# A change to a kernel

A Trainium2 kernel in Tile. Each change is traced through the code before it is run; then its result is given, and at the end why.

## The inputs

From the reference program:

~~~python
D_MODEL = 1024
BATCH = 1
SEQ = 512
DEPTH = 1
MIX_WIDTH = D_MODEL
ATTN_WIDTH = D_MODEL // 2
CONV_WIDTH = MIX_WIDTH - ATTN_WIDTH
HEAD_DIM = 64
N_HEADS = ATTN_WIDTH // HEAD_DIM
ROT_DIM = HEAD_DIM // 4
ROPE_THETA = 500000.0
MOBA_BLOCK = 256
MOBA_TOP_K = 3
Q_CHUNK = 64
CONV_WIDTH_K = 31
D_FF = 4 * D_MODEL
EPS = 1e-6
IN_COLS = 3 * ATTN_WIDTH + 2 * CONV_WIDTH
kernel_name = "hybrid_moba_conformer_parallel_heads"
_drawn_inputs = setup_inputs
def setup_inputs(seed: int = 0) -> dict:
    key = jax.random.key(seed)
    ks = jax.random.split(key, 16)
    f32 = jnp.float32
    L = DEPTH
    nrm = lambda k, shape, fan: jax.random.normal(k, shape, f32) * fan ** -0.5
    return {
        "x": jax.random.normal(ks[0], (BATCH, SEQ, D_MODEL), f32),
        "g_mix_norm": 1.0 + 0.02 * jax.random.normal(ks[1], (L, D_MODEL), f32),
        "w_in": nrm(ks[2], (L, D_MODEL, IN_COLS), D_MODEL),
        "b_glu": 0.02 * jax.random.normal(ks[3], (L, 2 * CONV_WIDTH), f32),
        "w_dw": nrm(ks[4], (L, CONV_WIDTH_K, 1, CONV_WIDTH), CONV_WIDTH_K),
        "b_dw": 0.02 * jax.random.normal(ks[5], (L, CONV_WIDTH), f32),
        "g_conv_ln": 1.0 + 0.02 * jax.random.normal(ks[6], (L, CONV_WIDTH), f32),
        "b_conv_ln": 0.02 * jax.random.normal(ks[7], (L, CONV_WIDTH), f32),
        "w_out": nrm(ks[8], (L, MIX_WIDTH, D_MODEL), MIX_WIDTH),
        "g_mlp_norm": 1.0 + 0.02 * jax.random.normal(ks[9], (L, D_MODEL), f32),
        "w_mlp_in": nrm(ks[10], (L, D_MODEL, D_FF), D_MODEL),
        "w_mlp_out": nrm(ks[11], (L, D_FF, D_MODEL), D_FF),
        "g_final": 1.0 + 0.02 * jax.random.normal(ks[12], (D_MODEL,), f32),
    }
def setup_inputs(seed=0):
    import zlib
    import numpy as np
    out = dict(_drawn_inputs(seed))
    spreads = {}
    factors = {'g_mix_norm': 5.251,
     'b_glu': 17.136,
     'b_dw': 13.095,
     'g_conv_ln': 58.118,
     'b_conv_ln': 22.66,
     'g_mlp_norm': 10.697,
     'g_final': 23.416}
    for name, (base, spread) in spreads.items():
        noise = np.random.default_rng([zlib.crc32(name.encode()), seed]).standard_normal(out[name].shape)
        drawn = base * np.exp(spread * noise) if base else spread * noise
        out[name] = __import__('jax').numpy.asarray(drawn.astype(out[name].dtype))
    for name, factor in factors.items():
        out[name] = (out[name] * factor).astype(out[name].dtype)
    return out
~~~

## The kernel

This version passes the check below.

~~~python
from collections import deque
from contextlib import ExitStack
import numpy as np
import concourse.bass as bass
import concourse.tile as tile
from concourse import mybir
from concourse._compat import with_exitstack
F32 = mybir.dt.float32
FR = mybir.dt.float32r
AF = mybir.ActivationFunctionType
OP = mybir.AluOpType
AX = mybir.AxisListType
P = 128
D = 1024
S = 512
NT = S // P
KD = D // P
AW = 512
CW = 512
NH = 8
HD = 64
HALF = 8
DFF = 4096
TAPS = 31
EPS = 1e-6
MASKED = -(2.0 ** 127)
POOL_BLOCKS = (0, 2)
CHUNK = 8
LAG = 3
PSTEP = 384
PCOLS = 1664
WARM = 24
C_BG = 0
C_BDW = 8
C_GLN = 12
C_BLN = 16
C_WDW = 20
C_COS = C_WDW + 4 * TAPS
C_SIN = C_COS + NT * HALF
C_G = C_SIN + NT * HALF
C_END = C_G + KD
@with_exitstack
def hybrid_layer(ctx: ExitStack, tc: tile.TileContext, x, pack, w_in, w_out, g_mlp, w1, w2, g_fin, out):
    nc = tc.nc
    perm = ctx.enter_context(tc.tile_pool(name="perm", bufs=1))
    psum = ctx.enter_context(tc.tile_pool(name="psum", bufs=8, space=bass.MemoryType.PSUM))
    ctx.enter_context(tc.manual_schedule())
    def acc(name):
        return psum.tile([P, 512], F32, tag="ps", name=name)
    def bank(name):
        return psum.tile([P, 512], F32, tag="ps", name=name)
    def f32(ap):
        return ap.bitcast(F32)
    def stat(name):
        return perm.tile([P, 1], F32, tag="st", name=name, bufs=32)
    def colblock(w, c):
        return w[:, c * P:(c + 1) * P].rearrange("(a p) b -> p a b", p=P)
    def rowpair(w, k, c0):
        return w[k * P:(k + 2) * P, c0:c0 + 512].rearrange("(a p) b -> p a b", p=P)
    srcs = []
    for i in range(4):
        srcs += [colblock(w_in, 16 + i), colblock(w_in, 12 + i)]
    for w in range(3):
        srcs += [rowpair(w_in, k, w * AW) for k in range(0, KD, 2)]
    for k0 in (0, 4):
        for hf in range(2):
            srcs += [rowpair(w_out, k, hf * 512) for k in (k0, k0 + 2)]
    for c in range(DFF // P // CHUNK):
        srcs += [colblock(w1, c * CHUNK + b) for b in range(CHUNK)]
        for hf in range(2):
            srcs += [rowpair(w2, c * CHUNK + k, hf * 512) for k in range(0, CHUNK, 2)]
    raws, parts = {}, {}
    RAW, SPL = 4, 3
    def load_unit():
        n = len(raws)
        if n < len(srcs):
            raw = perm.tile([P, 1024], F32, tag="raw", name=f"raw{n}", bufs=RAW)
            nc.sync.dma_start(raw.rearrange("p (a b) -> p a b", a=srcs[n].shape[1]), srcs[n])
            raws[n] = raw
    def split_unit(hi_eng=None):
        n = len(parts)
        if n < len(srcs):
            hi = perm.tile([P, 1024], FR, tag="wh", name=f"wh{n}", bufs=SPL)
            lo = perm.tile([P, 1024], FR, tag="wl", name=f"wl{n}", bufs=SPL)
            if hi_eng is nc.vector:
                nc.vector.tensor_copy(hi, raws[n])
            else:
                nc.scalar.copy(hi, raws[n])
            nc.vector.tensor_sub(lo, raws[n], f32(hi))
            a = srcs[n].shape[1]
            parts[n] = (hi.rearrange("p (a b) -> p a b", a=a), lo.rearrange("p (a b) -> p a b", a=a))
            load_unit()
    def resident_unit(hi, lo):
        n = len(parts)
        raw = raws[n].rearrange("p (a b) -> p a b", a=srcs[n].shape[1])
        nc.scalar.copy(hi, raw)
        nc.vector.tensor_sub(lo, raw, f32(hi))
        parts[n] = None
        nunit[0] += 1
        load_unit()
    nunit = [0]
    def unit(ahead=2):
        n = nunit[0]
        nunit[0] += 1
        while len(parts) < min(n + 1 + ahead, len(srcs)):
            split_unit()
        return parts[n]
    bgq = {"dve": deque(), "pool": deque()}
    credit = {"dve": 0.0, "pool": 0.0}
    share = {"dve": 0.6, "pool": 0.97}
    def background(us):
        for e, q in bgq.items():
            credit[e] += us * share[e]
            while q and credit[e] >= q[0][0]:
                cost, fn = q.popleft()
                credit[e] -= cost
                fn()
            if not q:
                credit[e] = min(credit[e], 0.0)
    def mm3(ps, sh, sl, mh, ml, first, last):
        nc.tensor.matmul(ps, sh, mh, start=first, stop=False)
        nc.tensor.matmul(ps, sh, ml, start=False, stop=False)
        nc.tensor.matmul(ps, sl, mh, start=False, stop=last)
        background(3 * mh.shape[-1] / 2400)
    xt = [perm.tile([P, D], F32, tag="x", name=f"x{t}", bufs=NT) for t in range(NT)]
    pk = perm.tile([P, C_END], F32, name="pk")
    for t in range(2):
        nc.sync.dma_start(xt[t], x[t * P:(t + 1) * P, :])
    nc.sync.dma_start(pk, pack)
    load_unit()
    load_unit()
    for t in range(2, NT):
        nc.sync.dma_start(xt[t], x[t * P:(t + 1) * P, :])
    load_unit()
    load_unit()
    mhalf = perm.tile([P, 1], F32, name="mhalf")
    nc.gpsimd.memset(mhalf, -0.5)
    ident = perm.tile([P, P], F32, name="ident")
    nc.gpsimd.memset(ident, 1.0)
    nc.gpsimd.affine_select(ident, ident, pattern=[[-1, P]], base=0, channel_multiplier=1,
                            compare_op=OP.is_equal, fill=0.0)
    warm = bank("warm")
    for _ in range(WARM):
        nc.tensor.transpose(warm[:, 0:P], ident, ident)
    identr = perm.tile([P, P], FR, name="identr")
    nc.vector.tensor_copy(identr, ident)
    maskf = perm.tile([P, P], F32, name="maskf")
    nc.gpsimd.memset(maskf, 0.0)
    nc.gpsimd.affine_select(maskf, maskf, pattern=[[-1, P]], base=0, channel_multiplier=1,
                            compare_op=OP.is_ge, fill=MASKED)
    maskr = perm.tile([P, P], FR, name="maskr")
    nc.vector.tensor_copy(maskr, maskf)
    def rsqrt_of(ssq, scale, add, name):
        ms = stat(f"ms_{name}")
        nc.gpsimd.tensor_scalar(ms, ssq, scale, add, op0=OP.mult, op1=OP.add)
        r = stat(f"r_{name}")
        nc.gpsimd.tensor_tensor(r, ms, mhalf, op=OP.pow)
        return r
    phA = ExitStack()
    pa = phA.enter_context(tc.tile_pool(name="pa", bufs=1))
    xh = perm.tile([P, KD, S], FR, tag="xh", name="xh")
    xl = perm.tile([P, KD, S], FR, tag="xl", name="xl")
    def norm1(t):
        xn = pa.tile([P, D], F32, tag="ptah", name=f"xn{t}", bufs=2)
        ssq = stat(f"ssq{t}")
        nc.scalar.activation(xn, xt[t], AF.Square, accum_out=ssq)
        r = rsqrt_of(ssq, 1.0 / D, EPS, f"n1{t}")
        nc.vector.tensor_scalar(xn, xt[t], r, None, op0=OP.mult)
        return xn
    KORD = (0, 2, 4, 6, 1, 3, 5, 7)
    def transpose_half(xns, hf):
        banks = [acc(f"tx{hf}{b}") for b in range(4)]
        for s in range(2):
            for c in KORD:
                nc.tensor.transpose(banks[c // 2][:, (c % 2) * 256 + s * P:(c % 2) * 256 + (s + 1) * P],
                                    xns[s][:, c * P:(c + 1) * P], ident)
        for c in KORD:
            tp = banks[c // 2][:, (c % 2) * 256:(c % 2 + 1) * 256]
            g = pk[:, C_G + c:C_G + c + 1]
            h, l = xh[:, c, hf * 256:(hf + 1) * 256], xl[:, c, hf * 256:(hf + 1) * 256]
            nc.scalar.activation(h, tp, AF.Copy, scale=g)
            nc.vector.scalar_tensor_tensor(l, tp, g, f32(h), op0=OP.mult, op1=OP.subtract)
    def block(ps, w, mh, ml, cols=slice(0, S)):
        for n, k in enumerate(KORD):
            mm3(ps[:, cols], w[0][:, k], w[1][:, k], mh[:, k, cols], ml[:, k, cols], n == 0, n == KD - 1)
    H0, H1 = slice(0, S // 2), slice(S // 2, S)
    xns = [norm1(0), norm1(1)]
    split_unit()
    transpose_half(xns, 0)
    split_unit()
    xns = [norm1(2), norm1(3)]
    hins, accs = {}, {}
    def wtap(i, j):
        c = C_WDW + i * TAPS + j
        return pk[:, c:c + 1]
    def conv_dve(i, j):
        if j == 0:
            nc.vector.tensor_scalar(accs[i], hins[i][:, 0:S], wtap(i, 0), pk[:, C_BDW + i:C_BDW + i + 1],
                                    op0=OP.mult, op1=OP.add)
        else:
            nc.vector.scalar_tensor_tensor(accs[i], hins[i][:, j:j + S], wtap(i, j), accs[i],
                                           op0=OP.mult, op1=OP.add)
    def conv_pool(i, j):
        if j == 0:
            nc.gpsimd.tensor_scalar(accs[i], hins[i][:, 0:S], wtap(i, 0), pk[:, C_BDW + i:C_BDW + i + 1],
                                    op0=OP.mult, op1=OP.add)
        else:
            tmp = pa.tile([P, S], F32, tag="ctmp", name=f"ct{i}_{j}", bufs=3)
            nc.scalar.activation(tmp, hins[i][:, j:j + S], AF.Copy, scale=wtap(i, j))
            nc.gpsimd.tensor_tensor(accs[i], accs[i], tmp, op=OP.add)
    def glu(i, zg, za):
        sg = pa.tile([P, S], F32, tag="sg", name=f"sg{i}", bufs=1)
        nc.scalar.activation(sg, zg, AF.Sigmoid, bias=pk[:, C_BG + 4 + i:C_BG + 5 + i])
        hin = pa.tile([P, TAPS - 1 + S], F32, tag="hin", name=f"hin{i}", bufs=4)
        nc.gpsimd.memset(hin[:, 0:TAPS - 1], 0.0)
        nc.vector.scalar_tensor_tensor(hin[:, TAPS - 1:], za, pk[:, C_BG + i:C_BG + i + 1], sg,
                                       op0=OP.add, op1=OP.mult)
        hins[i] = hin
        accs[i] = pa.tile([P, S], F32, tag="acc", name=f"acc{i}", bufs=4)
        e, fn, cost = ("pool", conv_pool, 1.33) if i in POOL_BLOCKS else ("dve", conv_dve, 0.67)
        for j in range(TAPS):
            bgq[e].append((cost, lambda i=i, j=j: fn(i, j)))
    z = [bank(f"u{n}") for n in range(3)]
    w = [unit(0), unit(1)]
    block(z[0], w[0], xh, xl, H0)
    block(z[1], w[1], xh, xl, H0)
    transpose_half(xns, 1)
    w.append(unit(0))
    block(z[2], w[2], xh, xl, H0)
    for n in range(3):
        block(z[n], w[n], xh, xl, H1)
        if n == 1:
            glu(0, z[0], z[1])
            split_unit()
    for n in range(3, 8):
        zn = bank(f"u{n}")
        block(zn, unit(), xh, xl)
        z.append(zn)
        if n % 2:
            glu(n // 2, z[n - 1], z[n])
    qTh = pa.tile([P, 4, S], FR, name="qTh")
    qTl = pa.tile([P, 4, S], FR, name="qTl")
    kTh = pa.tile([P, 4, S], FR, name="kTh")
    kTl = pa.tile([P, 4, S], FR, name="kTl")
    vh = pa.tile([P, NT, AW], FR, name="vh")
    vl = pa.tile([P, NT, AW], FR, name="vl")
    def kmajor(banks, mh, ml, k, w, kk, first, last):
        for t in range(NT):
            ts = slice(t * P, (t + 1) * P)
            mm3(banks[t], mh[:, k, ts], ml[:, k, ts], w[0][:, kk], w[1][:, kk], first, last)
    def rope(nm, t, ps):
        qf = pa.tile([P, AW], F32, tag="pr", name=f"{nm}f{t}", bufs=LAG + 1)
        nc.scalar.activation(qf, ps, AF.Copy, scale=HD ** -0.5 if nm == "q" else 1.0)
        qv = qf.rearrange("p (h d) -> p h d", h=NH)
        cos = pk[:, C_COS + t * HALF:C_COS + (t + 1) * HALF].unsqueeze(1).to_broadcast([P, NH, HALF])
        sin = pk[:, C_SIN + t * HALF:C_SIN + (t + 1) * HALF].unsqueeze(1).to_broadcast([P, NH, HALF])
        rt = pa.tile([P, 4, NH, HALF], F32, tag="rope", name=f"rp{nm}{t}", bufs=1)
        x1, x2 = qv[:, :, 0:HALF], qv[:, :, HALF:2 * HALF]
        nc.vector.tensor_tensor(rt[:, 0], x1, cos, op=OP.mult)
        nc.vector.tensor_tensor(rt[:, 1], x2, sin, op=OP.mult)
        nc.vector.tensor_tensor(rt[:, 2], x2, cos, op=OP.mult)
        nc.vector.tensor_tensor(rt[:, 3], x1, sin, op=OP.mult)
        nc.vector.tensor_tensor(x1, rt[:, 0], rt[:, 1], op=OP.subtract)
        nc.vector.tensor_tensor(x2, rt[:, 2], rt[:, 3], op=OP.add)
        return qf
    def rope_transpose(nm, t, qf):
        tp = bank(f"tp{nm}{t}")
        for p in range(4):
            nc.tensor.transpose(tp[:, p * P:(p + 1) * P], qf[:, p * P:(p + 1) * P], ident)
        h, l = (qTh, qTl) if nm == "q" else (kTh, kTl)
        tv = tp.rearrange("p (a b) -> p a b", a=4)
        hs, ls = h[:, :, t * P:(t + 1) * P], l[:, :, t * P:(t + 1) * P]
        nc.scalar.copy(hs, tv)
        nc.vector.tensor_sub(ls, tv, f32(hs))
    def project(nm, late):
        banks = [acc(f"{nm}{t}") for t in range(NT)]
        for kp in range(0, KD, 2):
            w = unit()
            for kk in range(2):
                kmajor(banks, xh, xl, kp + kk, w, kk, kp + kk == 0, kp + kk == KD - 1)
                if late:
                    late.popleft()()
        return banks
    def roped(nm, banks):
        qfs = [rope(nm, t, banks[t]) for t in range(NT)]
        return deque(lambda t=t: rope_transpose(nm, t, qfs[t]) for t in range(NT))
    share["dve"] = 0.7
    qb = project("q", deque())
    share["dve"] = 0.42
    kb = project("k", roped("q", qb))
    late = roped("k", kb)
    share["dve"] = 0.2
    vb = [acc(f"v{t}") for t in range(NT)]
    for kp in range(0, KD, 2):
        w = unit(1) if kp < 2 else None
        for kk in range(2):
            k = kp + kk
            if kp < 2:
                kmajor(vb, xh, xl, k, w, kk, k == 0, False)
                late.popleft()()
                late.popleft()()
    slots = [(h, qt) for h in range(NH) for qt in range(NT)]
    scored, probs, pT, tps = {}, {}, {}, {}
    def scores(h, qt):
        p, r0 = h // 2, (h % 2) * HD
        rows = slice(r0, r0 + HD)
        n = (qt + 1) * P
        qs = slice(qt * P, (qt + 1) * P)
        sp = bank(f"s{h}{qt}")
        qh, ql = qTh[rows, p, qs], qTl[rows, p, qs]
        kh, kl = kTh[rows, p, 0:n], kTl[rows, p, 0:n]
        nc.tensor.matmul(sp[:, 0:n], qh, kh, start=True, stop=False)
        nc.tensor.matmul(sp[:, 0:n], qh, kl, start=False, stop=False)
        nc.tensor.matmul(sp[:, 0:n], ql, kh, start=False, stop=False)
        nc.tensor.matmul(sp[:, qs], identr, maskr, start=False, stop=True)
        nm = stat(f"nm{h}{qt}")
        scored[h, qt] = sp, nm
    def row_max(h, qt):
        n = (qt + 1) * P
        sp, nm = scored[h, qt]
        nc.vector.tensor_reduce(nm, sp[:, 0:n], AX.X, OP.max, negate=True)
    def exponentials(h, qt):
        n = (qt + 1) * P
        sp, nm = scored.pop((h, qt))
        pr = pa.tile([P, S], F32, tag="pr", name=f"pr{h}{qt}", bufs=LAG + 1)
        sm = stat(f"sm{h}{qt}")
        nc.scalar.activation(pr[:, 0:n], sp[:, 0:n], AF.Exp, bias=nm, accum_out=sm)
        probs[h, qt] = pr, sm
    def normalise(h, qt):
        n = (qt + 1) * P
        pr, sm = probs[h, qt]
        rs = stat(f"rs{h}{qt}")
        nc.vector.reciprocal(rs, sm)
        nc.gpsimd.tensor_scalar(pr[:, 0:n], pr[:, 0:n], rs, 1.0, op0=OP.mult, op1=OP.mult)
    def prob_transpose(h, qt):
        pr, _ = probs.pop((h, qt))
        tp = bank(f"pt{h}{qt}")
        for j in range(qt + 1):
            nc.tensor.transpose(tp[:, j * P:(j + 1) * P], pr[:, j * P:(j + 1) * P], ident)
        tps[h, qt] = tp
    def key_tiles(pt, qt):
        back = 256 if qt == 3 else 0
        c0 = qt * P - back
        v = pt[:, c0:c0 + PSTEP * (qt + 1)].rearrange("p (a b) -> p a b", b=PSTEP)
        return v[:, :, back:back + P]
    def prob_high(h, qt):
        tp = tps[h, qt]
        if qt == 0:
            pT[h] = [pa.tile([P, PCOLS], FR, tag="ptah", name=f"ph{h}", bufs=2),
                     pa.tile([P, PCOLS], FR, tag="ptal", name=f"pl{h}", bufs=2)]
        nc.scalar.copy(key_tiles(pT[h][0], qt), tp[:, 0:(qt + 1) * P].rearrange("p (a b) -> p a b", b=P))
    def prob_low(h, qt):
        ph, pl = pT[h]
        tv = tps.pop((h, qt))[:, 0:(qt + 1) * P].rearrange("p (a b) -> p a b", b=P)
        nc.vector.tensor_sub(key_tiles(pl, qt), tv, f32(key_tiles(ph, qt)))
    mix, outs = {}, {}
    def values(h):
        p = h // 2
        ph, pl = pT.pop(h)
        op = bank(f"o{h}")
        outs[h] = op
        cs = slice(p * P, (p + 1) * P)
        for j in range(NT):
            q0 = j * P
            seen = slice(PSTEP * j + q0, PSTEP * j + S)
            mm3(op[:, q0:], vh[:, j, cs], vl[:, j, cs], ph[:, seen], pl[:, seen], j == 0, j == NT - 1)
    def mix_high(h):
        rows = slice((h % 2) * HD, (h % 2 + 1) * HD)
        nc.scalar.copy(mix["h"][rows, h // 2], outs[h][rows])
    def mix_low(h):
        p, rows = h // 2, slice((h % 2) * HD, (h % 2 + 1) * HD)
        op = outs.pop(h)
        nc.vector.tensor_sub(mix["l"][rows, p], op[rows], f32(mix["h"][rows, p]))
    ys = {}
    cps, cbs, lnr, yT = {}, {}, {}, {}
    def ln_transpose(t):
        cps[t] = acc(f"cp{t}")
        for i in range(4):
            nc.tensor.transpose(cps[t][:, i * P:(i + 1) * P], accs[i][:, t * P:(t + 1) * P], ident)
    def ln_stats(t):
        st = perm.tile([P, 6], F32, tag="bn", name=f"bn{t}", bufs=2)
        nc.vector.bn_stats(st, cps[t])
        mv = perm.tile([P, 2], F32, tag="mv", name=f"mv{t}", bufs=2)
        nc.vector.bn_aggr(mv, st)
        lnr[t] = mv, rsqrt_of(mv[:, 1:2], 1.0, EPS, f"ln{t}")
    def ln_scale(t):
        mv, r = lnr.pop(t)
        ys[t] = pa.tile([P, CW], F32, tag="hin", name=f"y{t}", bufs=4)
        nc.vector.tensor_scalar(ys[t], cps.pop(t), mv[:, 0:1], r, op0=OP.subtract, op1=OP.mult)
    def ln_back(i):
        cbs[i] = bank(f"cb{i}")
        for t in range(NT):
            nc.tensor.transpose(cbs[i][:, t * P:(t + 1) * P], ys[t][:, i * P:(i + 1) * P], ident)
    def ln_store(i):
        yT[i] = pa.tile([P, S], F32, tag="acc", name=f"yT{i}", bufs=4)
        nc.scalar.copy(yT[i], cbs.pop(i))
    def swish(i):
        nc.scalar.activation(yT[i], yT[i], AF.Silu, bias=pk[:, C_BLN + i:C_BLN + i + 1],
                             scale=pk[:, C_GLN + i:C_GLN + i + 1])
        nc.vector.tensor_copy(mix["h"][:, 4 + i], yT[i])
        nc.vector.tensor_sub(mix["l"][:, 4 + i], yT[i], f32(mix["h"][:, 4 + i]))
    events = []
    def at(place, fn, *args):
        events.append((place, len(events), fn, args))
    U = {}
    def take(n):
        U[n] = unit(0)
    def vmm(k, t):
        w, ts = U[17 + (k - 2) // 2], slice(t * P, (t + 1) * P)
        mm3(vb[t], xh[:, k, ts], xl[:, k, ts], w[0][:, k % 2], w[1][:, k % 2], False, k == KD - 1)
    def v_store(t):
        nc.scalar.copy(vh[:, t], vb[t])
        nc.vector.tensor_sub(vl[:, t], vb[t], f32(vh[:, t]))
    def mix_tiles():
        mix["h"] = perm.tile([P, KD, S], FR, tag="xh", name="mixh")
        mix["l"] = perm.tile([P, KD, S], FR, tag="xl", name="mixl")
    y0, y1 = {}, {}
    def omm(y, t, k, w, kk):
        if t not in y:
            y[t] = acc(f"y0{t}") if y is y0 else bank(f"y1{t}")
        ts = slice(t * P, (t + 1) * P)
        mm3(y[t], mix["h"][:, k, ts], mix["l"][:, k, ts], U[w][0][:, kk], U[w][1][:, kk], k == 0, False)
    def tap(e):
        if bgq[e]:
            bgq[e].popleft()[1]()
    NS = len(slots)
    for i, s in enumerate(slots):
        at(i, scores, *s)
        at(i + 0.2, row_max, *s)
        at(i + 0.6, exponentials, *s)
        at(i + 1.25, normalise, *s)
        at(i + LAG + 0.15, prob_transpose, *s)
        at(i + LAG + 0.4, prob_high, *s)
        at(i + LAG + 0.55, prob_low, *s)
    at(0, take, 17)
    at(0.7, split_unit)
    at(0.7, take, 18)
    at(3.2, split_unit)
    at(3.2, take, 19)
    for j in range(24):
        at(0.3 + j / 3, vmm, 2 + j // 4, j % 4)
    share["dve"] = share["pool"] = 0.0
    for i in range(10):
        at(i + 0.7, tap, "dve")
        at(i + 0.3, tap, "pool")
    at(7.9, mix_tiles)
    for t in range(NT):
        at(8.1 + 0.4 * t, v_store, t)
    for n, place in ((20, 5.7), (21, 8.7), (22, 10.7), (23, 29.5)):
        at(place, split_unit)
        at(place, take, n)
    for j in range(4):
        at(9.8 + j, ln_transpose, j)
        at(10.1 + j, ln_stats, j)
        at(11 + j, ln_scale, j)
        at(14.3 + j, ln_back, j)
        at(14.8 + j, ln_store, j)
    for h in range(NH):
        p = max(10.2, 4 * h + 8.3)
        at(p, values, h)
        at(p + 0.9, mix_high, h)
        at(p + 1.1, mix_low, h)
    for k in range(3):
        for j, d in enumerate((0.4, 1.4, 2.7, 3.4)):
            at(8 * k + 14 + d, omm, y0, j, k, 20 + k // 2, k % 2)
    for t, place in enumerate((34.5, 35.5, 37, 38)):
        for k in range(3):
            at(place + 0.2 * k, omm, y1, t, k, 22 + k // 2, k % 2)
    for i in range(4):
        at(34.5 + i / 2, swish, i)
    for t in range(NT):
        at(39 + t / 4, omm, y0, t, 3, 21, 1)
        at(40 + t / 4, omm, y1, t, 3, 23, 1)
    events.sort(key=lambda e: e[:2])
    for _, _, fn, args in events:
        fn(*args)
    phA.close()
    pm = ctx.enter_context(tc.tile_pool(name="pm", bufs=1, reuse_waits="tile"))
    gml = perm.tile([P, D], F32, tag="gbc", name="gmlpbc", bufs=1)
    nc.scalar.dma_start(gml, bass.AP(tensor=g_mlp.tensor, offset=g_mlp.offset, ap=[[0, P], [1, D]]))
    c0 = {}
    def half_ssq(t, name):
        hn = pm.tile([P, D], F32, tag="ostage", name=f"{name}{t}", bufs=2)
        ssq = stat(f"ssq0{name}{t}")
        nc.scalar.activation(hn[:, 0:512], xt[t][:, 0:512], AF.Square, accum_out=ssq)
        c0[t] = stat(f"c0{name}{t}")
        nc.gpsimd.tensor_scalar(c0[t], ssq, 1.0 / D, EPS, op0=OP.mult, op1=OP.add)
    def norm(t, g, name, done=None):
        hn = pm.tile([P, D], F32, tag="ostage", name=f"{name}n{t}", bufs=2)
        ssq = stat(f"ssq1{name}{t}")
        nc.scalar.activation(hn[:, 512:], xt[t][:, 512:], AF.Square, accum_out=ssq)
        r = rsqrt_of(ssq, 1.0 / D, c0[t], f"{name}{t}")
        for hf in range(2):
            cols = slice(hf * 512, (hf + 1) * 512)
            nc.vector.scalar_tensor_tensor(hn[:, cols], xt[t][:, cols], r, g[:, cols], op0=OP.mult, op1=OP.mult)
            if done:
                done(hn, t, cols)
        return hn
    ff = {}
    def ff_tiles(c):
        ff["h"] = pm.tile([P, CHUNK, S], FR, tag="ffh", name=f"ffh{c}")
        ff["l"] = pm.tile([P, CHUNK, S], FR, tag="ffl", name=f"ffl{c}")
    hTh = pm.tile([P, KD, S], FR, name="hTh")
    hTl = pm.tile([P, KD, S], FR, name="hTl")
    ff_tiles("w")
    for n in range(0, CHUNK, 2):
        resident_unit(ff["h"][:, n:n + 2], ff["l"][:, n:n + 2])
    def transpose_tile(t, src):
        for b in range(2):
            tp = acc(f"th{t}{b}")
            for j in range(4):
                c = 4 * b + j
                nc.tensor.transpose(tp[:, j * P:(j + 1) * P], src[:, c * P:(c + 1) * P], ident)
            h = hTh[:, 4 * b:4 * b + 4, t * P:(t + 1) * P]
            l = hTl[:, 4 * b:4 * b + 4, t * P:(t + 1) * P]
            tv = tp.rearrange("p (a b) -> p a b", a=4)
            nc.scalar.copy(h, tv)
            nc.vector.tensor_sub(l, tv, f32(h))
    hns = []
    for t in range(NT):
        for hf, ps in ((0, y0[t]), (1, y1[t])):
            cols = slice(hf * 512, (hf + 1) * 512)
            for k in range(4, KD):
                j = hf * 4 + k - 4
                ts = slice(t * P, (t + 1) * P)
                mm3(ps, mix["h"][:, k, ts], mix["l"][:, k, ts], ff["h"][:, j], ff["l"][:, j], False, k == KD - 1)
                if t and hf == 1 and k == 6:
                    transpose_tile(t - 1, hns[t - 1])
            if hf == 0 and t < 3:
                split_unit()
            nc.vector.tensor_add(xt[t][:, cols], xt[t][:, cols], ps)
            if hf == 0:
                half_ssq(t, "h")
        hns.append(norm(t, gml, "h"))
    NCH = DFF // P // CHUNK
    def relu_square(c, b, ps):
        rl = pm.tile([P, S], F32, tag="rl", name=f"rl{c}_{b}", bufs=2)
        nc.scalar.activation(rl, ps, AF.Relu)
        sq = pm.tile([P, S], F32, tag="sq", name=f"sq{c}_{b}", bufs=2)
        nc.vector.tensor_mul(sq, rl, rl)
        nc.scalar.copy(ff["h"][:, b], sq)
        nc.vector.tensor_sub(ff["l"][:, b], sq, f32(ff["h"][:, b]))
    def store(ot, t, cols):
        nc.sync.dma_start(out[t * P:(t + 1) * P, cols], ot[:, cols])
    gfi = None
    for c in range(NCH):
        ff_tiles(c)
        b0 = 0
        if c == 0:
            w = [unit(0) for n in range(3)]
            z = [bank(f"ff0_{n}") for n in range(3)]
            for n in range(3):
                block(z[n], w[n], hTh, hTl, H0)
            transpose_tile(3, hns[3])
            for n in range(3):
                block(z[n], w[n], hTh, hTl, H1)
                relu_square(c, n, z[n])
                if n < 2:
                    split_unit()
            b0 = 3
            gfi = perm.tile([P, D], F32, tag="gbc", name="gfinbc", bufs=1)
            nc.scalar.dma_start(gfi, bass.AP(tensor=g_fin.tensor, offset=g_fin.offset, ap=[[0, P], [1, D]]))
        for b in range(b0, CHUNK):
            ps = bank(f"ff{c}_{b}")
            block(ps, unit(), hTh, hTl)
            relu_square(c, b, ps)
        def zmm(ps, k, t, w, first, last):
            ts = slice(t * P, (t + 1) * P)
            mm3(ps, ff["h"][:, k, ts], ff["l"][:, k, ts], w[0][:, k % 2], w[1][:, k % 2], first, last)
        for hf in range(2):
            cols = slice(hf * 512, (hf + 1) * 512)
            banks = [acc(f"z{c}{hf}{t}") for t in range(NT)]
            final = c == NCH - 1 and hf == 1
            tail = CHUNK - 4 if final else CHUNK
            for kp in range(0, tail, 2):
                w = unit()
                for k in (kp, kp + 1):
                    for t in range(NT):
                        zmm(banks[t], k, t, w, k == 0, k == CHUNK - 1)
            if not final:
                for t in range(NT):
                    nc.vector.tensor_add(xt[t][:, cols], xt[t][:, cols], banks[t])
                    if c == NCH - 1:
                        half_ssq(t, "f")
                continue
            w = [unit(0), unit(1)]
            for t in range(NT):
                for k in range(tail, CHUNK):
                    zmm(banks[t], k, t, w[(k - tail) // 2], False, k == CHUNK - 1)
                nc.vector.tensor_add(xt[t][:, cols], xt[t][:, cols], banks[t])
                norm(t, gfi, "f", store)
def _rope_tables():
    inv = np.float32(500000.0) ** (-np.arange(HALF, dtype=np.float32) * np.float32(2.0) / np.float32(2 * HALF))
    ang = np.arange(S, dtype=np.float32)[:, None] * inv.astype(np.float32)[None, :]
    return np.cos(ang).astype(np.float32), np.sin(ang).astype(np.float32)
def kernel(x, g_mix_norm, w_in, b_glu, w_dw, b_dw, g_conv_ln, b_conv_ln, w_out, g_mlp_norm, w_mlp_in,
           w_mlp_out, g_final):
    import concourse.bacc as bacc
    from concourse.bass_utils import run_bass_kernel_spmd
    def arr(a):
        return np.ascontiguousarray(np.asarray(a))
    pack = np.empty((P, C_END), np.float32)
    pack[:, C_BG:C_BG + 8] = arr(b_glu).reshape(8, P).T
    pack[:, C_BDW:C_BDW + 4] = arr(b_dw).reshape(4, P).T
    pack[:, C_GLN:C_GLN + 4] = arr(g_conv_ln).reshape(4, P).T
    pack[:, C_BLN:C_BLN + 4] = arr(b_conv_ln).reshape(4, P).T
    pack[:, C_WDW:C_COS] = arr(w_dw).reshape(TAPS, 4, P).transpose(2, 1, 0).reshape(P, 4 * TAPS)
    cos, sin = _rope_tables()
    pack[:, C_COS:C_SIN] = cos.reshape(NT, P, HALF).transpose(1, 0, 2).reshape(P, NT * HALF)
    pack[:, C_SIN:C_G] = sin.reshape(NT, P, HALF).transpose(1, 0, 2).reshape(P, NT * HALF)
    pack[:, C_G:C_END] = arr(g_mix_norm).reshape(KD, P).T
    arrays = {
        "x": arr(x).reshape(S, D),
        "pack": pack,
        "w_in": arr(w_in).reshape(D, -1),
        "w_out": arr(w_out).reshape(D, D),
        "g_mlp": arr(g_mlp_norm).reshape(1, D),
        "w1": arr(w_mlp_in).reshape(D, DFF),
        "w2": arr(w_mlp_out).reshape(DFF, D),
        "g_fin": arr(g_final).reshape(1, D),
    }
    nc = bacc.Bacc("TRN2", target_bir_lowering=False, num_devices=1)
    args = [nc.dram_tensor(n, a.shape, F32, kind="ExternalInput").ap() for n, a in arrays.items()]
    args.append(nc.dram_tensor("out", (S, D), F32, kind="ExternalOutput").ap())
    with tile.TileContext(nc) as tc:
        hybrid_layer(tc, *args)
    r = run_bass_kernel_spmd(nc, [arrays], core_ids=[0])
    return r.results[0]["out"].reshape(1, S, D)
~~~

## The check

Each version is built for the chip and then run in the instruction-level simulator with its race detector on. The run must end, and the outputs must be finite and agree with the reference within bounds. A version can fail by a data race, a semaphore race, a deadlock, NaN or inf, wrong values, a read of memory that it has not written, or a refusal by the build. The simulator fills memory that was never written with NaN and refuses most reads of bytes that still belong to an earlier tile. Tile gives a tile its slot at its first write; tiles of one tag take their slots in the order in which the code first writes them, while other ready work may be reordered; a deadlock over slots is found when the kernel is built. The race detector takes semaphore waits and drains, with what follows from them, as order. Queue order serves between TensorE's matmuls and transposes, except in the row-tile case below; on another engine it does not order a compute instruction's write after an earlier compute instruction's read, whatever the distance. It also counts as data races, when nothing orders them, two engines on one PSUM bank and 32-partition quadrant, reads included; two matmuls from different row tiles of one tiling mode into one bank and quadrant; and two Pool instructions in which different Q7 cores both read or both write the same 16 partitions, the cores being counted from each operand's start partition. A wait on an engine's compute instruction covers its earlier compute instructions. Most reads of SBUF or PSUM bytes last written under another tensor's name are refused, padding included.

## Change 1, to the kernel above

~~~diff
--- before.py
+++ after.py
@@ -446,23 +446,25 @@
     at(7.9, mix_tiles)
     for t in range(NT):
         at(8.1 + 0.4 * t, v_store, t)
-    for n, place in ((20, 5.7), (21, 8.7), (22, 10.7), (23, 29.5)):
+    for n, place in ((20, 5.7), (21, 18.7), (22, 22.7), (23, 30.5)):
         at(place, split_unit)
         at(place, take, n)
     for j in range(4):
-        at(9.8 + j, ln_transpose, j)
-        at(10.1 + j, ln_stats, j)
-        at(11 + j, ln_scale, j)
-        at(14.3 + j, ln_back, j)
-        at(14.8 + j, ln_store, j)
+        at(10.4 + 1.5 * j, ln_transpose, j)
+        at(10.7 + 1.5 * j, ln_stats, j)
+        at(11.5 + 1.5 * j, ln_scale, j)
+        at(18.3 + j, ln_back, j)
+        at(18.8 + j, ln_store, j)
     for h in range(NH):
         p = max(10.2, 4 * h + 8.3)
         at(p, values, h)
         at(p + 0.9, mix_high, h)
         at(p + 1.1, mix_low, h)
     for k in range(3):
-        for j, d in enumerate((0.4, 1.4, 2.7, 3.4)):
+        for j, d in enumerate((0.4, 1.7, 3.4)):
             at(8 * k + 14 + d, omm, y0, j, k, 20 + k // 2, k % 2)
+    for k, place in enumerate((28.6, 29.4, 33.5)):
+        at(place, omm, y0, 3, k, 20 + k // 2, k % 2)
     for t, place in enumerate((34.5, 35.5, 37, 38)):
         for k in range(3):
             at(place + 0.2 * k, omm, y1, t, k, 22 + k // 2, k % 2)
~~~

### Trace

1. The diff, in order.
 - The `take`/`split_unit` tuple moves units 21, 22 and 23 from 8.7/10.7/29.5 to 18.7/22.7/30.5. Tags `wh`/`wl` (3 slots) and `raw` (4 slots).
 - `ln_transpose/ln_stats/ln_scale` go to 10.4/10.7/11.5 + 1.5j. Tags `ps`, `bn`, `mv`, `st`, `hin`.
 - `ln_back/ln_store` go to 18.3/18.8 + j. Tags `ps`, `acc`.
 - `omm` on `y0[0..2]` moves to offsets 0.4, 1.7, 3.4.
 - `omm` on `y0[3]` gets places 28.6, 29.4, 33.5 for k = 0, 1, 2. One `ps` bank.

2. Weight units. Does each split find a slot and come before its first use? `unit(1)` for v leaves parts 0..17. The splits at 0.7, 3.2 and 5.7 make 18, 19 and 20; 18.7 makes 21, 22.7 makes 22, 30.5 makes 23. The length of `parts` is therefore right for every `take(n)`, because `at(place, split_unit)` is registered before `take` at the same place.
 - Unit 21 reuses unit 18's slot. Unit 18 serves vmm k = 4, 5, which finish before 8, so it is free.
 - Unit 22 reuses 19's slot, last read at 0.3 + 23/3 = 7.97, so it is free.
 - Unit 23 reuses 20's slot. Unit 20 serves y0 with k = 0, 1: 14.4, 15.7, 17.4, 22.4, 23.7, 25.4, and for t = 3 at 28.6 and 29.4. The last is 29.4, the split is at 30.5. At the old place 29.5 it would also have cleared, by 0.1.

3. First uses. Unit 21 (`20 + k // 2` with k = 2) is first read at 30.4, after 18.7. Unit 22 is first read at 34.5, after 22.7. Unit 23 is first read at 34.5 + 0.4 = 34.9, after 30.5. `U[n]` exists at each read, so there is no KeyError.

4. Raw tiles. `split_unit` ends with `load_unit()`, so raw 24 is loaded at 5.7, 25 at 18.7, 26 at 22.7 and 27 at 30.5. Each takes the slot of raw n−4, whose last reader is the `tensor_sub` traced just before. The `resident_unit` calls run after the event list and find raws 24..27 present and `len(parts)` = 24.

5. Layer norm. Are all conv taps issued before the transpose? The last `tap` is at 9.7; the first transpose moved later, to 10.4, and the number of taps is unchanged. Transposes are at 10.4, 11.9, 13.4, 14.9; stats at 10.7, 12.2, 13.7, 15.2; scale at 11.5, 13.0, 14.5, 16.0. `lnr[t]` is written 0.8 before its pop. Only one `mv` is alive at a time against 2 slots.

6. `ys[t]` takes a `hin` slot from 11.5 on; the taps that read `hins` are all earlier. `ln_back(0)` at 18.3 reads all four `ys`, the last of which is written at 16.0. `yT[0]` is first written at 18.8 in tag `acc`; the last read of any `accs` is `ln_transpose(3)` at 14.9. `ln_store(3)` is at 21.8 and `swish` begins at 34.5, so its data is there. `ys` is last read at 21.3, long before `phA.close()`.

7. Is `mix` written before each `omm` reads it? `mix_low(h)` falls at max(10.2, 4h + 8.3) + 1.1: h0 11.3, h1 13.4, h2 17.4, h3 21.4, h4 25.4, h5 29.4, h6 33.4, h7 37.4. Index k needs heads 2k and 2k+1.
 - k = 0 needs 13.4; first read 14.4.
 - k = 1 needs 21.4; first read 22.4, and `y0[3]` at 29.4.
 - k = 2 needs 29.4; first read 30.4, and `y0[3]` at 33.5.
 - k = 3 needs 37.4; first read 39.
 The near-tie at 29.4 between `mix_low(5)` and `omm(y0, 3, 1)` touches different k, so its order does not matter.

8. Accumulation flags. `y0[3]` runs k = 0 (start, 28.6), k = 1 (29.4), k = 2 (33.5, unit 21, kk = 0), k = 3 (39.75), then k = 4..7. The start comes first and once, in a bank of its own. The Trainium skill says a `first_mm` clears the written bits of the whole 2 KiB bank in its quadrants; no other group is open in this bank. `y0[0..2]` are started at 14.4, 15.7 and 17.4 and also ascend in k. No term is dropped or doubled.

9. PSUM slots. Do more than 8 `ps` tiles overlap in code order, which could be a build deadlock? Lifetimes:
 - score bank i: i to i + 0.6, i ≤ 31.
 - transpose bank: n.15 to n.55, n = 3..34.
 - `vb`: released 8.1..9.3.
 - `cp`: 10.4–11.5, 11.9–13.0, 13.4–14.5, 14.9–16.0.
 - `cb`: 18.3–18.8, then + 1 each.
 - `o`: 10.2–11.3, 12.3–13.4, 16.3–17.4, 20.3–21.4, 24.3–25.4, 28.3–29.4, 32.3–33.4, 36.3–37.4.
 - `y0`: from 14.4, 15.7, 17.4, 28.6; `y1`: from 34.5, 35.5, 37, 38.

10. Counts at the crowded places.
 - 8.15: 4 `vb` + score + pt = 6 at most.
 - 10.45: cp + o + score + pt = 4.
 - 15.4: cp + y0[0] + score + pt = 4.
 - 20.4: 3 y0 + cb + o + score + pt = 7.
 - 29.2: 4 y0 + o + score + pt = 7.
 - 34.5: 4 y0 + y1[0] + pt = 6.
 - 37.0: 4 y0 + 3 y1 + o7 = 8.
 - 38: o7 released at 37.4, 8 `y` banks = 8.
 None exceeds 8. The peaks at 37 and 38 do not depend on the moved lines, since all four y0 are open by then anyway. After the events, y0[0] and y1[0] are released by the `tensor_add`s of t = 0 before `transpose_tile(0)` asks for banks in t = 1.

11. Bank conflicts. A new tile in a bank waits for its predecessor's readers, which waited on its matmuls. Could odd and even heads (row tiles at 0 and 64) meet in one bank with only queue order between them? Between any two score tiles of one bank, `row_max` and `exponentials` of the first must finish, and those wait on its last matmul. The moved `omm`s and transposes use all 128 rows.

12. Stat slots. The `st` tag has 32; live are at most nm, sm, rs, ms and r of neighbouring slots, with `r_ln` kept 0.8. `ptah`/`ptal` and `pr` keep their places. Shapes and operands are unchanged, so engine legality and space do not move.

13. Weighing. Every moved write still precedes its reads, every slot has a released predecessor in code order, and each accumulator starts once. The riskiest new access is unit 23's split into unit 20's slot at 30.5, closed by the last read of unit 20 at 29.4 (`enumerate((28.6, 29.4, 33.5))`). Next is PSUM at 37.0 with exactly 8, closed by `mix_low(7)` at 37.4 coming before `y1[3]` at 38. The forecast is a pass.

Verdict before the run: it passes the check (chance of passing: 95 in 100).

### Result

The version passed the check.

## Why change 1 passed

A near version deadlocked:

~~~text
DeadlockException: Deadlock detected!
Tile raw27_2098 (needed by I-2099, InstDMACopy from kernel.py::78) is waiting for a slot of tag 'raw' of pool 'perm' (bufs=4); all of that tag's slots are held by raw23_1301, raw24_1390, raw25_1805, raw26_1928.
Tile wh23_2094 (needed by I-2096, InstTensorCopy from kernel.py::88) is waiting for a slot of tag 'wh' of pool 'perm' (bufs=3); all of that tag's slots are held by wh20_1386, wh21_1801, wh22_1924.
Tile pt70_2133 (needed by I-2134, InstMatmult from kernel.py::339) is waiting for a slot of tag 'ps' of pool 'psum' (bufs=8); all of that tag's slots are held by pt62_2083, pt63_2110, s71_2077, s72_2104, s73_2127, y00_1672, y01_1714, y02_1767.
[cut]
~~~

From that version to this one:

~~~diff
--- before.py
+++ after.py
@@ -447,5 +447,5 @@
     for t in range(NT):
         at(8.1 + 0.4 * t, v_store, t)
-    for n, place in ((20, 5.7), (21, 18.7), (22, 22.7), (23, 29.5)):
+    for n, place in ((20, 5.7), (21, 18.7), (22, 22.7), (23, 30.5)):
         at(place, split_unit)
         at(place, take, n)
@@ -464,6 +464,6 @@
         for j, d in enumerate((0.4, 1.7, 3.4)):
             at(8 * k + 14 + d, omm, y0, j, k, 20 + k // 2, k % 2)
-    for k in range(3):
-        at(33.5 + k / 2, omm, y0, 3, k, 20 + k // 2, k % 2)
+    for k, place in enumerate((28.6, 29.4, 33.5)):
+        at(place, omm, y0, 3, k, 20 + k // 2, k % 2)
     for t, place in enumerate((34.5, 35.5, 37, 38)):
         for k in range(3):
~~~

The fragile place is unit 23's `wh`/`wl` slot. With three slots, unit 23 takes unit 20's, so every read of unit 20 that TensorE cannot reach while that split waits must be issued before `split_unit` for 23. Here `enumerate((28.6, 29.4, 33.5))` puts the last read, `omm(y0, 3, 1)`, at 29.4, and `(23, 30.5)` puts the split after it.

In the near version the split stood at 29.5, while `at(33.5 + k / 2, omm, y0, 3, ...)` read unit 20 at 33.5 and 34.0. The message shows wh23 waiting on wh20, wh21 and wh22, and raw27 waiting behind it: raw23's slot is free only once unit 23 is split.

The copy into wh23 sits on ScalarE and its `tensor_sub` on VectorE, so the exponentials from 29.6 and `prob_low` from 29.55 stayed behind them. That leaves s71, s72, s73, pt62 and pt63 holding banks with y00, y01, y02, eight in all. pt70, at 31.15, finds none. TensorE therefore never reaches the reads at 33.5 and 34.0 that would free wh20.

The deciding rule, from the message and the code under `manual_schedule`: a slot's last reader must be issued before the new tile's first write wherever the queues cannot get past that write. By order, the second hunk alone removes the fault, since the last read at 29.4 then comes before the old split at 29.5; the first hunk alone does not, since 30.5 still comes before the reads at 33.5 and 34.0. Neither hunk alone is run.

On a chip. No chip run of this version is shown, and a pass in the simulator leaves that open.

The trace in hindsight. The forecast was right. Step 2 decided it: unit 20's last read at 29.4, unit 23's split at 30.5. Step 10 has one false count: "8.15: 4 `vb` + score + pt". `v_store(0)` is at 8.1, so 3 `vb` remain and the sum is 5; the stated maximum of 6 is still an upper bound. The other bank counts recompute, with 8 at 37.0 and at 38. Step 2's remark that 29.5 "would also have cleared, by 0.1" holds in issue order, but is not run. The pass settles the slot and bank doubts of steps 2 and 10 for the build.

To carry over. When reads of a weight unit or its split are moved in a manually ordered schedule, list every remaining read of the unit whose slot the split takes and check that the last is placed before the split, since a copy that waits holds up the later work of ScalarE and VectorE.
